# A change to a kernel

A Trainium2 kernel in Tile. Each change is traced through the code before it is run; then its result is given, and at the end why.

## The inputs

From the reference program:

~~~python
D_MODEL = 1024
BATCH = 1
SEQ = 1024
DEPTH = 1
PLE_DIM = 256
ATTN_HEADS = 8
ATTN_KV_HEADS = 2
ATTN_HEAD_DIM = 64
ATTN_GROUPS = ATTN_HEADS // ATTN_KV_HEADS
WINDOW = 128
ATTN_BLOCK = 128
ROPE_THETA = 10000.0
DN_HEADS = 4
DN_HEAD_DIM = 128
DN_CONV = 4
DN_CHUNK = 64
D_FF = 4 * D_MODEL
EPS = 1e-6
ATTN_Q = ATTN_HEADS * ATTN_HEAD_DIM
ATTN_KV = ATTN_KV_HEADS * ATTN_HEAD_DIM
DN_W = DN_HEADS * DN_HEAD_DIM
MIX_WIDTH = ATTN_Q + DN_W
SPLIT_SIZES = (ATTN_Q, ATTN_KV, ATTN_KV, DN_W, DN_W, DN_W, DN_W, DN_HEADS, DN_HEADS)
D_IN = sum(SPLIT_SIZES)
CONV_CH = 3 * DN_W
D_MIX = D_MODEL
POOL_WINDOWS = (2, 4, 8, 16)
POOL_GROUPS = len(POOL_WINDOWS)
POOL_CH = 64
POOL_WIDTH = POOL_GROUPS * POOL_CH
MAX_WIN = max(POOL_WINDOWS)
HGRN_WIDTH = D_MIX - POOL_WIDTH
HGRN_HEAD_DIM = 128
HGRN_HEADS = HGRN_WIDTH // HGRN_HEAD_DIM
CHUNK = 64
D_FF_2 = 4 * D_MODEL
RMS_EPS = 1e-5
IN_WIDTH = POOL_WIDTH + 4 * HGRN_WIDTH
_drawn_inputs = setup_inputs
def setup_inputs(seed=0):
    out = dict(first_inputs(seed))
    for name, value in second_inputs(seed + 1).items():
        if name != "x":
            out[name + "_2"] = value
    return out
def setup_inputs(seed=0):
    import zlib
    import numpy as np
    out = dict(_drawn_inputs(seed))
    spreads = {}
    factors = {'norm_mix': 3.431,
     'dn_norm': 5.731,
     'sinks': 64.0,
     'norm_mlp': 8.507,
     'norm_ple': 200.0,
     'p': 6.068,
     'w_ple_gate': 8.0,
     'w_ple_proj': 6.09}
    for name, (base, spread) in spreads.items():
        noise = np.random.default_rng([zlib.crc32(name.encode()), seed]).standard_normal(out[name].shape)
        drawn = base * np.exp(spread * noise) if base else spread * noise
        out[name] = __import__('jax').numpy.asarray(drawn.astype(out[name].dtype))
    for name, factor in factors.items():
        out[name] = (out[name] * factor).astype(out[name].dtype)
    return out
~~~

## The kernel

This version passes the check below. Parts that the changes do not touch are left out, as marked.

~~~python
import numpy as np
from contextlib import ExitStack
import concourse.bass as bass
import concourse.tile as tile
from concourse import mybir
from concourse._compat import with_exitstack
F32 = mybir.dt.float32
F32R = mybir.dt.float32r
I32 = mybir.dt.int32
ACTF = mybir.ActivationFunctionType
ALU = mybir.AluOpType
AX = mybir.AxisListType
S = 1024
D = 1024
KD = D // 128
H = 512
NC = S // 128
COLS = {}
_n = 0
for _name, _w in [
    ("norm_mix", 8), ("norm_mlp", 8), ("norm_ple", 8), ("norm_final", 8), ("norm_mix_2", 8),
    ("norm_mlp_2", 8), ("final_2", 8), ("conv", 48), ("dn_norm", 1), ("hgrn_g", 6), ("lb", 6),
    ("pool_scale", 2), ("a_log", 4), ("dt_bias", 4), ("sinks", 8), ("pool_inv", 2),
]:
    COLS[_name] = (_n, _n + _w)
    _n += _w
NSMALL = _n
CC = {}
_n = 0
for _name, _w in [
    ("ident", 128), ("ones", 128), ("perm", 128), ("triu", 128), ("slow", 128), ("masks", 7 * 128),
    ("amask", 256), ("sel", 8), ("pool_first", 32),
]:
    CC[_name] = (_n, _n + _w)
    _n += _w
NCONST, NFIRST = _n, 384
TAPS = None
BK = {}
@with_exitstack
def block_kernel(ctx: ExitStack, tc: tile.TileContext, A):
    nc = tc.nc
    V, SC, G, PE = nc.vector, nc.scalar, nc.gpsimd, nc.tensor
    const = ctx.enter_context(tc.tile_pool(name="const", bufs=1))
    pt = ctx.enter_context(tc.tile_pool(name="pt", bufs=2))
    pw = ctx.enter_context(tc.tile_pool(name="pw", bufs=3))
    pu = ctx.enter_context(tc.tile_pool(name="pu", bufs=32))
    ph = ctx.enter_context(tc.tile_pool(name="ph", bufs=1))
    pd = ctx.enter_context(tc.tile_pool(name="pd", bufs=1))
    psm = ctx.enter_context(tc.tile_pool(name="psm", bufs=2, space=bass.MemoryType.PSUM))
    psx = ctx.enter_context(tc.tile_pool(name="psx", bufs=2, space=bass.MemoryType.PSUM))
    dram = ctx.enter_context(tc.tile_pool(name="dram", bufs=1, space=bass.MemoryType.DRAM))
    def tl(pool, tag, bufs, w=H, dt=F32):
        return pool.tile([128, w], dt, tag=tag, name=tag, bufs=bufs)
    def tt(tag):
        return tl(pt, tag, TBUFS[tag])
    def ty(i):
        return tl(ph, f"y{i}", NY[i])
    def tz():
        return tl(ph, "z", NZ)
    def tx():
        return tl(ph, "x", NX, H + 3)
    def td(role, lane, dt=F32):
        return tl(pd, f"{role}{lane}", 2 if role == "tmp" else 1, dt=dt)
    turn = [0, 0, 0]
    def nxt(i, n):
        turn[i] = (turn[i] + 1) % n
        return turn[i]
    def tr(dt=F32):
        i = nxt(0, 24)
        return td(ROLES[i // 3], i % 3, dt)
    def th(h, k):
        i = HTAGS[h][k]
        return tx()[:, 0:H] if i == "x" else tz() if i == "z" else ty(int(i))
    def tu():
        return pu.tile([128, H], F32R, tag="u", name="u")
    def mmps():
        return psm.tile([128, H], F32, tag="m", name="m")
    def axps(lane=None):
        lane = nxt(1, 3) if lane is None else lane
        return psx.tile([128, H], F32, tag=f"x{lane}", name=f"x{lane}")
    def sm(w, tag):
        return tl(pt, tag, 3, w)
    def tap(name, t):
        if TAPS is not None and name in TAPS:
            nc.sync.dma_start(out=TAPS[name], in_=t)
    smalls = const.tile([128, NSMALL], F32, name="smalls")
    nc.scalar.dma_start(out=smalls, in_=A["smalls"])
    consts = [const.tile([128, n], F32, name=f"consts{i}") for i, n in enumerate((NFIRST, NCONST - NFIRST))]
    def small(name, i=0, n=1):
        a = COLS[name][0] + i
        return smalls[:, a:a + n]
    def cst(name):
        a, b = CC[name]
        return consts[0][:, a:b] if b <= NFIRST else consts[1][:, a - NFIRST:b - NFIRST]
    ident, ones, triu, slow = cst("ident"), cst("ones"), cst("triu"), cst("slow")
    def mask(l):
        return cst("masks")[:, l * 128:(l + 1) * 128]
    def b4(ap, n=4):
        return ap.unsqueeze(1).to_broadcast([128, n, 128])
    def g4(t, n=4):
        return t.rearrange("p (a b) -> p a b", a=n)
    def col4(ap3):
        return ap3.to_broadcast([128, ap3.shape[1], 128])
    def odd(t, l, n=1):
        if n == 1:
            return t.rearrange("p (n x b) -> p n x b", x=2, b=1 << l)[:, :, 1]
        return t.rearrange("p (c n x b) -> p c n x b", c=n, x=2, b=1 << l)[:, :, :, 1]
    def odd4(ap, l):
        a = odd(ap, l)
        return a.unsqueeze(1).to_broadcast([128, 4] + list(a.shape[1:]))
    def half4(t, l):
        return t[:, 0:256].rearrange("p (c n b) -> p c n b", c=4, b=1 << l)
    def hs(h):
        return slice(h * H, (h + 1) * H)
    def cs(c):
        return slice(c * 128, (c + 1) * 128)
    def split(src, hi, lo, eng=V):
        SC.copy(hi, src)
        eng.tensor_tensor(lo, src, hi.bitcast(F32), ALU.subtract)
    early = []
    def load_w(src, queue=nc.sync):
        if early and queue is nc.sync:
            return early.pop(0)
        raw = tl(pw, "wr", 2, 1024)[:, :src.shape[-1]]
        queue.dma_start(out=raw, in_=src)
        hi, lo = [tl(pw, t, 3, 1024, F32R)[:, :src.shape[-1]] for t in ("wh", "wl")]
        split(raw, hi, lo)
        return hi, lo
    def acc(ps, w, off, x):
        whi, wlo = w
        for k, (xh, xl) in enumerate(x):
            s = slice(off + k * 128, off + (k + 1) * 128)
            PE.matmul(ps, whi[:, s], xh, start=(k == 0), stop=False)
            PE.matmul(ps, whi[:, s], xl, start=False, stop=False)
            PE.matmul(ps, wlo[:, s], xh, start=False, stop=(k == len(x) - 1))
    def rsqrt(v, r, a):
        V.tensor_scalar(r.bitcast(I32), v.bitcast(I32), 1, None, ALU.arith_shift_right)
        V.tensor_scalar(r.bitcast(I32), r.bitcast(I32), -1.0, float(0x5F3759DF), ALU.mult, ALU.add)
        for _ in range(3):
            V.tensor_tensor(a, r, r, ALU.mult)
            V.scalar_tensor_tensor(a, v, -0.5, a, ALU.mult, ALU.mult)
            V.scalar_tensor_tensor(r, a, 1.5, r, ALU.add, ALU.mult)
        return r
    def rms(x, eps, r=None):
        a = tt("ac")
        SC.activation(a, x[0], ACTF.Square)
        for k in range(1, KD):
            sq = tt("sq")
            if r is not None and k % 2:
                G.tensor_tensor(sq, x[k], x[k], ALU.mult)
            else:
                SC.activation(sq, x[k], ACTF.Square)
            V.tensor_tensor(a, a, sq, ALU.add)
        yield
        ps = axps()
        for c in range(4):
            PE.matmul(ps[:, c:c + 1], a[:, cs(c)], ones[:, 0:1], start=True, stop=True)
        v, r, w = sm(4, "v4"), sm(4, "r4") if r is None else r, sm(4, "a4")
        V.tensor_scalar(v, ps[:, 0:4], 1.0 / D, eps, ALU.mult, ALU.add)
        rsqrt(v, r, w)
        d = tt("ac")
        V.tensor_tensor(g4(d), b4(ident), col4(r.unsqueeze(2)), ALU.mult)
        yield
        ps = axps()
        PE.matmul(ps, ones, d, start=True, stop=True)
        return ps
    def scaled(x, g, r):
        u = []
        for k in range(KD):
            f = tt("f")
            V.scalar_tensor_tensor(f, x[k], g[:, k:k + 1], r, ALU.mult, ALU.mult)
            hi, lo = tu(), tu()
            split(f, hi, lo, G if k % 2 else V)
            u.append((hi, lo))
        return u
    def normed(x, g, eps):
        return scaled(x, g, (yield from rms(x, eps)))
    def proj(u, srcs, evac, halves=(0, 1), head=0, tail=0, between=None, per=1):
        n = len(srcs)
        two = lambda a, b: [range(i, min(i + 2, b)) for i in range(a, b, 2)]
        steps = [(g, (h,)) for h in halves for g in two(0, head)]
        steps += [(g, halves) for g in two(head, n - tail)]
        steps += [(g, (h,)) for h in halves for g in two(n - tail, n)]
        for g, hv in steps:
            ws = [load_w(srcs[i]) for i in g]
            for h in hv:
                for i, w in zip(g, ws):
                    for m in range(per):
                        ps = mmps()
# ... lines 190 to 195 left out
    def run(*tasks):
        for t in tasks:
            for _ in t:
                pass
    def value(task):
        while True:
            try:
                next(task)
            except StopIteration as e:
                return e.value
    beside = []
    def tick():
        for t in beside[:]:
            if next(t, "end") == "end":
                beside.remove(t)
    def aside(task):
        next(task)
        beside.append(task)
    def weave(tasks, fill=None, rate=1.0):
        tasks, live, due = list(tasks), {}, 0.0
# ... lines 216 to 230 left out
    def mix_new(name):
        return {"d": dram.tile([D, S], F32, name=name), "u": {}, "done": set()}
    def mix_out(mix, i, h, f, direct):
        mix["done"].add((h, i))
        if direct:
            hi, lo = tu(), tu()
            split(f, hi, lo)
            mix["u"][h, i] = (hi, lo)
        else:
            nc.sync.dma_start(out=mix["d"][cs(i), hs(h)], in_=f)
    def mix_in(mix, h, rows):
        x = []
        for i in rows:
            if (h, i) not in mix["u"]:
                f = tt("f")
                nc.sync.dma_start(out=f, in_=mix["d"][cs(i), hs(h)])
                hi, lo = tu(), tu()
                split(f, hi, lo)
                mix["u"][h, i] = (hi, lo)
            x.append(mix["u"][h, i])
        return x
    def mixed(mix, h, rows):
        while not all((h, i) in mix["done"] for i in rows):
            yield
    def out_first(mix, rows, W, per, src, dst, *halves):
        n = [0]
        def ev(i, h, ps):
            n[0] += 1
            f = tt(("sq", "ac")[n[0] % 2])
            nc.sync.dma_start(out=f, in_=src[cs(i), hs(h)])
            V.tensor_tensor(f, ps, f, ALU.add)
            nc.sync.dma_start(out=dst[cs(i), hs(h)], in_=f)
        x = {}
        for h in halves:
            yield from mixed(mix, h, rows)
            x[h] = mix_in(mix, h, rows)
        yield from proj(x, W, ev, halves, per=per)
    def out_last(mix, rows, W, per, src, h):
        def ev(i, h, ps):
            x = th(h, i)
            nc.sync.dma_start(out=x, in_=src[cs(i), hs(h)])
            V.tensor_tensor(x, ps, x, ALU.add)
            hh[h][i] = x
        yield from mixed(mix, h, rows)
        yield from proj({h: mix_in(mix, h, rows)}, W, ev, (h,), per=per)
    def head_out(lane, new, o, eps, gcol, gate, mix, i, h, direct, row=None):
        sq = new()
        SC.activation(sq, o, ACTF.Square)
        v, r, a = sm(4, "hv"), sm(4, "hr"), sm(4, "ha")
        V.tensor_reduce(v, g4(sq), AX.X, ALU.add)
        if row is not None:
            V.tensor_tensor(v, v, row, ALU.mult)
# ... lines 283 to 285 left out
        if row is not None:
            V.tensor_tensor(r, r, row, ALU.mult)
        G.tensor_tensor(g4(o), g4(o), col4(r.unsqueeze(2)), ALU.mult)
        yield
        ps = axps(lane)
        for c in range(4):
            PE.transpose(ps[:, cs(c)], o[:, cs(c)], ident)
        f = new()
        V.scalar_tensor_tensor(f, ps, gcol, gate, ALU.mult, ALU.mult)
        mix_out(mix, i, h, f, direct)
    class Parts(list):
        def __init__(self, f):
            self.f, self.task = f, [None, None]
        def __call__(self):
            def go(h):
                self.append((yield from self.f(h)))
            h = self.task.index(None)
            self.task[h] = go(h)
            aside(self.task[h])
        def __getitem__(self, h):
            if len(self) <= h:
                run(*self.task[:h + 1])
            return list.__getitem__(self, h)
    def norm(gname, eps):
        return Parts(lambda h: normed(hh[h], small(gname, 0, KD), eps))
    xs, hm = dram.tile([D, S], F32, name="xs"), dram.tile([D, S], F32, name="hm")
# ... lines 312 to 314 left out
    r8 = const.tile([128, NC], F32, name="r8")
    def start(h):
        for k in range(KD):
            t = th(h, k)
            nc.sync.dma_start(out=t, in_=A["xT"][cs(k), hs(h)])
            xx[h].append(t)
        for k in range(KD):
            hi, lo, g = tu(), tu(), small("norm_mix", k)
            SC.activation(hi, xx[h][k], ACTF.Copy, scale=g)
            V.scalar_tensor_tensor(lo, xx[h][k], g, hi.bitcast(F32), ALU.mult, ALU.subtract)
            xg[h].append((hi, lo))
        Rs[h] = td("b", 1 + h)
        SC.copy(Rs[h], value(rms(xx[h], 1e-6, r8[:, 4 * h:4 * h + 4])))
    early += [load_w(A["w_in"][16 + i], nc.scalar) for i in range(2)]
    nc.scalar.dma_start(out=consts[0], in_=A["consts"][:, 0:NFIRST])
    start(0)
    nc.scalar.dma_start(out=consts[1], in_=A["consts"][:, NFIRST:])
    ba = const.tile([128, 64], F32, name="ba")
    ba3 = ba.rearrange("p (c x) -> p c x", c=NC)
    wba = const.tile([128, 128], F32R, name="wba")
# ... lines 335 to 338 left out
    SC.copy(w3[:, :, 0:8], r3)
    V.tensor_tensor(w3[:, :, 8:16], r3, w3[:, :, 0:8].bitcast(F32), ALU.subtract)
    def gates_in(h):
        ps = mmps()
# ... lines 343 to 348 left out
        for c in range(4):
            PE.matmul(baT[:, c * 8:c * 8 + 8], baF[0:16, cs(c)], cst("sel")[0:16, :], start=True, stop=True)
        V.tensor_tensor(
            ba3[:, 4 * h:4 * h + 4], baT[:, 0:32].rearrange("p (c x) -> p c x", c=4),
            r8[:, 4 * h:4 * h + 4].unsqueeze(2).to_broadcast([128, 4, 8]), ALU.mult,
        )
    def attn_in():
# ... lines 356 to 358 left out
        def rope_in(h):
            for t, n in ((cosT, "cos"), (sinT, "sin")):
                nc.scalar.dma_start(out=t[h], in_=A[n][:, hs(h)])
                G.tensor_tensor(t[h], t[h], Rs[h], ALU.mult)
        def ev(i, h, ps):
# ... lines 364 to 367 left out
            if i < 5:
                PE.matmul(pp, cst("perm"), x, start=True, stop=True)
                t = tt("r")
                V.tensor_tensor(t, pp, sinT[h], ALU.mult)
                G.tensor_tensor(x, x, cosT[h], ALU.mult)
                G.tensor_tensor(d, x, t, ALU.add)
            else:
                for c in range(4):
                    PE.transpose(pp[:, cs(c)], x[:, cs(c)], ident)
                V.tensor_tensor(g4(d), g4(pp), col4(r8[:, 4 * h:4 * h + 4].unsqueeze(2)), ALU.mult)
        rope_in(0)
        t = proj(xg, [A["w_in"][16 + i] for i in range(6)], ev, head=6)
        for i in range(XB):
            next(t)
        start(1)
        rope_in(1)
        for i in range(6 - XB):
            next(t)
        gates_in(0)
        u[0] = scaled(xx[0], small("norm_mix", 0, KD), Rs[0])
        run(t)
        gates_in(1)
        u[1] = scaled(xx[1], small("norm_mix", 0, KD), Rs[1])
        return dst[:4], dst[4], dst[5]
    qkv = attn_in()
    def c3(name, w=32):
        t = const.tile([128, w], F32, name=name)
        return t, t.rearrange("p (c x) -> p c x", x=4)
    beta, beta3 = c3("beta")
    tmp, tmp3 = c3("tmp")
    SC.activation(beta3, ba3[:, :, 0:4], ACTF.Sigmoid)
    xa, xa3 = c3("xa")
    V.tensor_tensor(xa3, ba3[:, :, 4:8], small("dt_bias", 0, 4).unsqueeze(1).to_broadcast([128, NC, 4]), ALU.add)
    ea = const.tile([128, 4], F32, name="ea")
    SC.activation(ea, small("a_log", 0, 4), ACTF.Exp)
    SC.activation(tmp, xa, ACTF.Abs)
    SC.activation(tmp, tmp, ACTF.Exp, scale=-1.0)
    zz, _ = c3("zz")
    V.tensor_scalar(zz, tmp, 2.0, None, ALU.add)
    V.reciprocal(zz, zz)
    V.tensor_tensor(zz, zz, tmp, ALU.mult)
    z2, _ = c3("z2")
    V.tensor_tensor(z2, zz, zz, ALU.mult)
    V.tensor_scalar(tmp, z2, 1.0 / 17, 1.0 / 15, ALU.mult, ALU.add)
    for i in (13, 11, 9, 7, 5, 3, 1):
        V.tensor_tensor(tmp, tmp, z2, ALU.mult)
        V.tensor_scalar(tmp, tmp, 1.0 / i, None, ALU.add)
    V.scalar_tensor_tensor(tmp, tmp, 2.0, zz, ALU.mult, ALU.mult)
    V.scalar_tensor_tensor(tmp, xa, 0.0, tmp, ALU.max, ALU.add)
    gg, gg3 = c3("gg")
    V.tensor_tensor(gg3, tmp3, ea.unsqueeze(1).to_broadcast([128, NC, 4]), ALU.mult)
    V.tensor_scalar(gg, gg, -1.0, None, ALU.mult)
    ps = axps()
    PE.matmul(ps[:, 0:32], triu, gg, start=True, stop=True)
    PE.matmul(ps[:, 32:64], slow, gg, start=True, stop=True)
    PE.matmul(ps[:, 64:96], ones, gg, start=True, stop=True)
    dec, dec3 = c3("dec", 96)
    SC.activation(dec, ps[:, 0:96], ACTF.Exp)
    eG3, ekd3, dl3 = dec3[:, 0:8], dec3[:, 8:16], dec3[:, 16:24]
    neg, neg3 = c3("neg")
    V.tensor_scalar(neg, dec[:, 0:32], -1.0, None, ALU.mult)
    tap("gg", gg)
    tap("beta", beta)
    def attn(lane, qr, kr, vT, n, kv):
        blocks = [n] if n == 0 else [n - 1, n]
        nb = len(blocks)
        w = nb * 128
        r = slice(kv * 64, kv * 64 + 64)
        am = cst("amask")[:, 256 - w:256].unsqueeze(1).to_broadcast([128, 2, w])
        po = axps(lane)
        for jj in range(2):
            ps = axps(lane)
            p3 = ps[:, :2 * w].rearrange("p (j k) -> p j k", j=2)
            for i in range(2):
                q = qr[2 * jj + i][n // 4][r, cs(n % 4)]
                if n % 4 == 0:
                    for b, m in enumerate(blocks):
                        PE.matmul(p3[:, i, cs(b)], q, kr[m // 4][r, cs(m % 4)], start=True, stop=True)
                else:
                    PE.matmul(p3[:, i], q, kr[n // 4][r, (n % 4 - 1) * 128:(n % 4 + 1) * 128], start=True, stop=True)
            e = td("ab"[jj], lane)
            e3 = e[:, :2 * w].rearrange("p (j k) -> p j k", j=2)
            V.tensor_tensor(e3, p3, am, ALU.add)
            yield
            m, nm, den, s2 = sm(2, "am"), sm(2, "an"), sm(2, "ad"), sm(2, "as")
            sk = small("sinks", kv * 4 + 2 * jj, 2)
            V.tensor_reduce(m, e3, AX.X, ALU.max)
            V.tensor_tensor(m, m, sk, ALU.max)
            V.tensor_scalar(nm, m, -1.0, None, ALU.mult)
            for i in range(2):
                SC.activation(e3[:, i], e3[:, i], ACTF.Exp, bias=nm[:, i:i + 1], accum_out=s2[:, i:i + 1])
            V.tensor_tensor(den, sk, m, ALU.subtract)
            SC.activation(den, den, ACTF.Exp)
            V.tensor_tensor(den, den, s2, ALU.add)
# ... lines 462 to 466 left out
            for q in range(nb):
                for i in range(2):
                    PE.transpose(pp[:, cs(2 * q + i)], e3[:, i, cs(q)], ident)
            pT = td("tmp", lane)
            SC.copy(pT[:, :2 * w], pp[:, :2 * w])
            yield
            for q, m in enumerate(blocks):
                b = (m % 4) * 128 + kv * 64
                PE.matmul(po[r, jj * 256:jj * 256 + 256], vT[m // 4][:, b:b + 64],
# ... lines 476 to 483 left out
    tails = const.tile([128, 36], F32, name="tails")
    V.memset(tails, 0.0)
    def delta_in(j, h):
        y = []
        z = tz()
        def ev(i, h, ps):
# ... lines 490 to 502 left out
            for s in (1, 2, 3):
                V.scalar_tensor_tensor(t, x[:, 3 - s:3 - s + H], cw(3 - s), t, ALU.mult, ALU.add)
            r = tt("r")
            SC.activation(r, t, ACTF.Sigmoid)
            G.tensor_tensor(t, t, r, ALU.mult)
            y.append(t)
        return (y, z), proj(u, [A["w_in"][4 * j + i] for i in range(4)], ev, (h,))
    states = {}
    def delta(lane, j, h, y, z):
# ... lines 512 to 519 left out
        ps = axps(lane)
        for i in range(2):
            sq = td("tmp", lane)
            SC.activation(sq, y[i], ACTF.Square)
            for c in range(4):
                PE.matmul(ps[:, 4 * i + c:4 * i + c + 1], sq[:, cs(c)], ones[:, 0:1], start=True, stop=True)
        n2, rn, w8 = sm(8, "n2"), sm(8, "rn"), sm(8, "w8")
        V.tensor_scalar(n2, ps[:, 0:8], 1e-6, None, ALU.add)
        rsqrt(n2, rn, w8)
        kn, bb, qs = sm(4, "kn"), sm(4, "bb"), sm(4, "qs")
        V.tensor_tensor(kn, n2[:, 4:8], rn[:, 4:8], ALU.mult)
        V.tensor_tensor(bb, rn[:, 4:8], rn[:, 4:8], ALU.mult)
        V.tensor_tensor(bb, bb, flat(beta3), ALU.mult)
        V.tensor_scalar(qs, rn[:, 0:4], 128.0 ** -0.5, None, ALU.mult)
        gt = td("tmp", lane)
        G.tensor_tensor(g4(gt), b4(triu), col4(sl(gg3)), ALU.mult)
        ps = axps(lane)
        PE.matmul(ps, slow, gt, start=True, stop=True)
        dT = td("a", lane)
        SC.activation(dT, ps, ACTF.Exp)
        G.tensor_tensor(g4(dT), g4(dT), b4(triu), ALU.mult)
        yield
        ps = axps(lane)
        for c in range(4):
            PE.matmul(ps[:, cs(c)], kF[:, cs(c)], kF[:, cs(c)], start=True, stop=True)
        U = td("b", lane)
# ... lines 546 to 548 left out
        ps = axps(lane)
# ... lines 550 to 554 left out
        ps = axps(lane)
        for c in range(4):
            PE.transpose(ps[:, cs(c)], U[:, cs(c)], ident)
        L = td("c", lane)
        SC.copy(L, ps)
        X = td("d", lane)
# ... lines 561 to 563 left out
        for l in range(1, 5):
# ... lines 565 to 567 left out
            Y, T = td("a", lane), td("b", lane)
# ... lines 569 to 576 left out
        for l in range(5, 7):
# ... lines 578 to 580 left out
            Y, T = td("a", lane), td("b", lane)
# ... lines 582 to 602 left out
        ps = axps(lane)
# ... lines 604 to 609 left out
        ps = axps(lane)
        for c in range(4):
            PE.transpose(ps[:, cs(c)], vF[:, cs(c)], ident)
        vr = td("tmp", lane)
        V.tensor_tensor(g4(vr), g4(ps), col4(kn.unsqueeze(2)), ALU.mult)
        ps = axps(lane)
        for c in range(4):
# ... lines 617 to 620 left out
        ps = axps(lane)
        for c in range(4):
            PE.matmul(ps[:, cs(c)], X[:, cs(c)], vr[:, cs(c)], start=True, stop=True)
        un = td("g", lane)
        V.tensor_tensor(g4(un), g4(ps), col4(bb.unsqueeze(2)), ALU.mult)
        st = states.get(j)
        c1 = 1 if st is None else 0
        pq = axps(lane)
        for c in range(4):
# ... lines 630 to 637 left out
            if st is None:
                st = tl(ph, f"S{j}", 1, 128)
                SC.copy(st, pk[:, 0:128])
            else:
# ... lines 642 to 650 left out
        r = slice(c1 * 128, H)
        V.tensor_tensor(g4(o[:, r], 4 - c1), g4(pq[:, r], 4 - c1), col4(eG3[:, c0 + c1:c0 + 4, j:j + 1]), ALU.mult)
        V.tensor_tensor(o[:, r], o[:, r], po[:, r], ALU.add)
        yield from head_out(lane, lambda: td("tmp", lane), o, 1e-6, small("dn_norm"), z, mix, 4 + j, h, h == 1 or j >= 2, qs)
    i_ = {}
    def delta_ins(*jh):
        for j, h in jh:
            x, t = delta_in(j, h)
            yield from t
            i_[j, h] = x
    def after(fill, key, make):
        def task(lane):
            while key not in i_:
                next(fill, None)
            yield from make(lane, *i_.pop(key))
        return task
    run(delta_ins((0, 0)))
# ... lines 668 to 672 left out
    def fills():
        yield from delta_ins(*order[3:])
        yield from out_first(mix, range(4), wa, 2, A["xT"], hm, 0, 1)
        yield from out_last(mix, range(4, 8), wb, 2, hm, 0)
        un()
    fill = fills()
    weave([after(fill, jh, lambda lane, *x, jh=jh: delta(lane, *jh, *x)) for jh in order], fill, R1)
    run(out_last(mix, range(4, 8), wb, 2, hm, 1))
    un()
    def taph(name):
        for h in range(2):
            for k in range(KD):
                tap(f"{name}{h}{k}", hh[h][k])
    def mlp(u, up, dn, between, before=None):
        for g in range(8):
            hid = [[], []]
            def ev(i, h, ps):
                hi, lo = tr(F32R), tr(F32R)
                hid[h].append((hi, lo))
                r = tt("r")
                SC.activation(r, ps, ACTF.Relu)
                V.tensor_tensor(r, r, r, ALU.mult)
                split(r, hi, lo)
            run(proj(u, [up[4 * g + i] for i in range(4)], ev, head=UP_HEAD if g == 0 else 0))
            both = [((p,), (0, 1)) for p in range(2)]
# ... lines 698 to 717 left out
    def ple_in():
        def part(src):
            raw, hi, lo = ty(2), tr(F32R), tr(F32R)
            nc.sync.dma_start(out=raw, in_=src)
            split(raw, hi, lo)
            return hi, lo
        for h in range(2):
            pp_[h] += [part(A["pT"][cs(k), hs(h)]) for k in range(2)]
            wp.extend(part(A["w_proj"][2 * h + i]) for i in range(2))
    ug = norm("norm_ple", 1e-6)
    mlp(un, A["w_up"], A["w_down"], ug, ple_in)
    ug()
    taph("h2_")
    def ple_ev(i, h, ps):
        r = tt("r")
        SC.activation(r, ps, ACTF.Sigmoid)
        p2_ = axps()
        acc(p2_, wp[i // 2], (i % 2) * 256, pp_[h])
        V.tensor_tensor(r, r, p2_, ALU.mult)
        G.tensor_tensor(hh[h][i], hh[h][i], r, ALU.add)
    gfm = const.tile([128, KD], F32, name="gfm")
    V.tensor_tensor(gfm, small("norm_final", 0, KD), small("norm_mix_2", 0, KD), ALU.mult)
    g2 = const.tile([128, KD], F32, name="g2")
    V.tensor_tensor(g2, small("norm_final", 0, KD), small("norm_final", 0, KD), ALU.mult)
    v, rr, vw = [const.tile([128, 16], F32, name=f"ms{i}") for i in range(3)]
    def spread(r):
        d = tt("ac")
        V.tensor_tensor(g4(d), b4(ident), col4(r.unsqueeze(2)), ALU.mult)
        yield
        p = axps()
        PE.matmul(p, ones, d, start=True, stop=True)
        return p
    def norms(h):
        sums = [tt("ac"), tt("ac")]
        for k in range(KD):
            sq = tt("sq")
            SC.activation(sq, hh[h][k], ACTF.Square)
            for i, a in enumerate(sums):
                g = g2[:, k:k + 1] if i else 1.0
                if k:
                    V.scalar_tensor_tensor(a, sq, g, a, ALU.mult, ALU.add)
                else:
                    V.tensor_scalar(a, sq, g, None, ALU.mult)
        yield
        ps = axps()
        for i, a in enumerate(sums):
            for c in range(4):
                PE.matmul(ps[:, 4 * i + c:4 * i + c + 1], a[:, cs(c)], ones[:, 0:1], start=True, stop=True)
        v1, v2 = v[:, 8 + 4 * h:12 + 4 * h], v[:, 4 * h:4 * h + 4]
        V.tensor_scalar(v1, ps[:, 0:4], 1.0 / D, 1e-6, ALU.mult, ALU.add)
        V.tensor_scalar(v2, ps[:, 4:8], 1.0 / D, None, ALU.mult)
        V.scalar_tensor_tensor(v2, v1, 1e-5, v2, ALU.mult, ALU.add)
        now = slice(4, 16) if h else slice(0, 4)
        rsqrt(v[:, now], rr[:, now], vw[:, now])
        return scaled(hh[h], gfm, (yield from spread(rr[:, 4 * h:4 * h + 4])))
    def keep():
        for h in range(2):
            r = yield from spread(rr[:, 8 + 4 * h:12 + 4 * h])
            for k in range(KD):
                V.scalar_tensor_tensor(hh[h][k], hh[h][k], small("norm_final", k), r, ALU.mult, ALU.mult)
                nc.scalar.dma_start(out=xs[cs(k), hs(h)], in_=hh[h][k])
                if k % KEEP == KEEP - 1:
                    yield
# ... lines 781 to 783 left out
    lbs = const.tile([128, 6], F32, name="lbs")
    lbm = const.tile([128, 6], F32, name="lbm")
    V.tensor_tensor(lbm, small("lb", 0, 6), small("lb", 0, 6), ALU.subtract)
    SC.activation(lbm, lbm, ACTF.Exp)
    V.reciprocal(lbs, lbm)
    V.tensor_tensor(lbm, lbm, lbs, ALU.mult)
    V.tensor_tensor(lbs, lbm, lbm, ALU.subtract)
    V.tensor_scalar(lbm, lbs, -1.0, 1.0, ALU.mult, ALU.add)
    mix = mix_new("mix2")
    wbd = ty(2)[:, 0:256]
    nc.scalar.dma_start(out=wbd, in_=A["pool_w"])
    def pool_in():
        x = [[tr(), tr()], [tr(), tr()]]
        def ev(i, h, ps):
            SC.copy(x[i][h], ps)
        return x, ev
    def pool_mix(lane, x):
        def add(s, h, w, r=slice(0, 128)):
            o = ty(nxt(2, 3))
            (G if h else V).tensor_tensor(o[r, w:], s[h][r, w:], s[h][r, :H - w], ALU.add)
            if h:
                G.tensor_tensor(o[r, 0:w], s[1][r, 0:w], s[0][r, H - w:], ALU.add)
            else:
                G.tensor_copy(o[r, 0:w], s[0][r, 0:w])
            return o
        for i in range(2):
# ... lines 810 to 814 left out
            for h in range(2):
                t = add(s, h, 8 if i else 2, slice(64, 128))
                SC.copy(t[0:64, :], s[h][0:64, :])
                o.append(t)
                f = 0 if h else 16
                V.scalar_tensor_tensor(t[:, f:], t[:, f:], small("pool_inv", i), x[i][h][:, f:], ALU.mult, ALU.subtract)
                if f:
                    V.tensor_tensor(t[:, 0:f], t[:, 0:f], cst("pool_first")[:, i * 16:(i + 1) * 16], ALU.mult)
                    V.tensor_tensor(t[:, 0:f], t[:, 0:f], x[i][h][:, 0:f], ALU.subtract)
            for h in range(2):
                yield
# ... lines 826 to 830 left out
    def hgrn_in(j):
        t = [[tr() for _ in range(4)] + [tz()] for _ in range(2)]
        def ev(i, h, ps):
# ... lines 834 to 839 left out
            elif i == 2:
                e = ty(0)
                SC.copy(e, ps)
                pp = axps()
                for c in range(4):
                    PE.transpose(pp[:, cs(c)], e[:, cs(c)], ident)
                SC.copy(vT, pp)
            else:
                d = g if i else q
                SC.activation(d, ps, ACTF.Sigmoid)
                V.tensor_tensor(d, ps, d, ALU.mult)
        return t, ev
    states2 = {}
    def hgrn(lane, j, h, q, f, k, vT, g, direct):
        sc = tx()[:, 0:H]
        ps = axps(lane)
        for c in range(4):
            PE.matmul(ps[:, cs(c)], k[:, cs(c)], q[:, cs(c)], start=True, stop=True)
        V.tensor_tensor(g4(sc), g4(ps), b4(ident), ALU.mult)
        yield
        V.tensor_tensor(q, q, f, ALU.mult)
        for l in range(7):
            b = 1 << l
            ps = axps(lane)
            if l < TOP2:
                for c in range(4):
                    PE.matmul(ps[:, c * 64:c * 64 + 64], k[:, cs(c)], odd(q[:, cs(c)], l), start=True, stop=True)
                V.copy_predicated(odd(sc, l, 4), odd4(mask(l).bitcast(I32), l), half4(ps, l))
            else:
                at = [(slice(i, i + b), slice(i + b, i + 2 * b)) for i in range(0, 128, 2 * b)]
                for e, o in at:
                    for c in range(4):
                        PE.matmul(ps[e, c * b:c * b + b], g4(k)[:, c, e], g4(q)[:, c, o], start=True, stop=True)
                    SC.copy(g4(sc)[e, :, o], ps[e, :4 * b].rearrange("p (c n) -> p c n", c=4))
            yield
            nb = H // (2 * b)
            q4, k4, f4 = [t.rearrange("p (n x b) -> p n x b", x=2, b=b) for t in (q, k, f)]
            t0, t1 = f4[:, :, 0, b - 1:b], f4[:, :, 1, b - 1:b]
            V.tensor_tensor(q4[:, :, 1], q4[:, :, 1], t0.to_broadcast([128, nb, b]), ALU.mult)
            G.tensor_tensor(k4[:, :, 0], k4[:, :, 0], t1.to_broadcast([128, nb, b]), ALU.mult)
            G.tensor_tensor(t1, t0, t1, ALU.mult)
        ps = axps(lane)
        for c in range(4):
            PE.transpose(ps[:, cs(c)], k[:, cs(c)], ident)
        kT = ty(lane)
        SC.copy(kT, ps)
        yield
        pk = axps(lane)
        for c in range(4):
            PE.matmul(pk[:, cs(c)], kT[:, cs(c)], vT[:, cs(c)], start=True, stop=True)
        states, st, S4 = [], states2.get(j), ty(lane)
        for c in range(4):
            states.append(st)
            new = S4[:, cs(c)]
            if st is None:
# ... lines 895 to 901 left out
        for c in range(4):
            PE.matmul(po[:, cs(c)], sc[:, cs(c)], vT[:, cs(c)], start=True, stop=states[c] is None)
            if states[c] is not None:
                PE.matmul(po[:, cs(c)], q[:, cs(c)], states[c], start=False, stop=True)
        o = ty(lane)
        SC.copy(o, po)
        yield from head_out(lane, lambda: ty(lane), o, 1e-5, small("hgrn_g", j), g, mix, 2 + j, h, direct)
    i_ = {}
    def ins(pool, *js, head=0):
# ... lines 911 to 924 left out
    for _ in t:
# ... lines 926 to 931 left out
    def fills2():
        for j in range(1, 6):
            yield from ins(False, j)
            done.add(j)
        yield from out_first(mix, range(6), wa, 1, xs, hm, 0, 1)
    done = {0}
    def task2(lane, j, h):
        while j not in done:
            next(fill, None)
        yield from hgrn(lane, j, h, *i_.pop((j, h)), j >= 4)
    fill = fills2()
    tasks = [lambda lane, j=j, h=h: task2(lane, j, h) for j in range(6) for h in range(2)]
    tasks.insert(POOL_AT, lambda lane: pool_mix(lane, *i_.pop("pool")))
    weave(tasks, fill, R5)
    run(out_last(mix, range(6, 8), wb, 4, hm, 0))
    un()
    run(out_last(mix, range(6, 8), wb, 4, hm, 1))
    un()
    taph("h5_")
    def final(h):
        r = yield from rms(hh[h], 1e-5)
        for k in range(KD):
            t = hh[h][k]
            V.scalar_tensor_tensor(t, t, small("final_2", k), r, ALU.mult, ALU.mult)
            (nc.sync, nc.scalar)[k % 2 if h else 0].dma_start(out=A["out"][cs(k), hs(h)], in_=t)
    mlp(un, A["w_up_2"], A["w_down_2"], lambda: aside(final(0)))
    run(final(1))
    taph("h6_")
NX, NY, NZ = 3, (4, 3, 3), 4
HTAGS = "xxx0z121", "000zzz21"
XB = 5
TOP2 = 5
ROLES = ("a", "b", "c", "d", "e", "g", "tmp", "tmp")
R5, R1 = 0.6, 0.35
POOL_AT = 2
KEEP = 2
RA = 0.1
WO_TAIL, UP_HEAD, GATE_HEAD, GATE_TAIL, IN2_HEAD = 4, 4, 4, 4, 6
TBUFS = {"sq": 2, "ac": 2, "r": 2, "f": 2}
def _consts():
    c = np.zeros((128, NCONST), np.float32)
    i = np.arange(128)
    def put(name, v):
        c[: v.shape[0], CC[name][0]:CC[name][0] + v.shape[1]] = v
    put("ident", np.eye(128))
    put("ones", np.ones((128, 128)))
    put("triu", i[:, None] <= i[None, :])
    put("slow", i[:, None] > i[None, :])
    put("perm", (i[:, None] ^ 32) == i[None, :])
    ms = []
    for l in range(7):
        b = 1 << l
        same = (i[:, None] // (2 * b)) == (i[None, :] // (2 * b))
        ms.append(same & ((i[:, None] // b) % 2 == 0) & ((i[None, :] // b) % 2 == 1))
    put("masks", np.concatenate(ms, 1))
    prev = np.where(i[None, :] > i[:, None], 0.0, -1e30)
    cur = np.where(i[None, :] <= i[:, None], 0.0, -1e30)
    put("amask", np.concatenate([prev, cur], 1))
    put("sel", (np.arange(16)[:, None] % 8) == np.arange(8)[None, :])
    first = np.zeros((128, 32))
    for t in range(2):
        for half in range(2):
            win = (2, 4, 8, 16)[2 * t + half]
            first[half * 64:half * 64 + 64, t * 16:(t + 1) * 16] = 1.0 / np.minimum(np.arange(16) + 1, win)
    put("pool_first", first)
    return c
def _rope():
    inv = (1.0 / (np.float32(10000.0) ** (np.arange(32, dtype=np.float32) * np.float32(2.0 / 64)))).astype(np.float32)
    ang = (np.arange(S, dtype=np.float32)[:, None] * inv[None, :]).astype(np.float32).astype(np.float64)
    cos, sin = np.cos(ang).T.astype(np.float32), np.sin(ang).T.astype(np.float32)
    return np.concatenate([cos] * 4, 0), np.concatenate([-sin, sin] * 2, 0)
def _pack(w):
    k, n = w.shape
    return w.reshape(k // 128, 128, n // 128, 128).transpose(2, 1, 0, 3).reshape(n // 128, 128, k)
def _pack_part(w, per):
    k, n = w.shape
    w = w.reshape(k // 128, 128, n // 128 // per, per, 128).transpose(2, 1, 3, 0, 4)
    return w.reshape(n // 128 // per, 128, per * k)
def _pack_down(w):
    return w.reshape(8, 4, 128, 4, 2, 128).transpose(0, 3, 2, 4, 1, 5).reshape(32, 128, 1024)
def _cols(v):
    return v.reshape(-1, 128).T
def _arrays(x, p, norm_mix, w_in, conv_w, a_log, dt_bias, dn_norm, sinks, w_o, norm_mlp, w_up, w_down,
# ... lines 1015 to 1027 left out
    cols += [k, v]
    a["w_in"] = _pack(np.concatenate(cols, 1))
    a["w_ba"] = w[:, 2816:2824].reshape(8, 128, 8).transpose(1, 0, 2).reshape(128, 64)
    wo = w_o[0]
    rows = []
    for j in range(4):
        rows += [wo[j * 64:(j + 1) * 64], wo[(4 + j) * 64:(5 + j) * 64]]
    a["w_o"] = np.concatenate([_pack_part(t, 2) for t in (np.concatenate(rows, 0), wo[512:])], 0)
    a["w_up"], a["w_down"] = _pack(w_up[0]), _pack_down(w_down[0])
    a["w_gate"] = _pack(w_ple_gate[0])
# ... lines 1038 to 1040 left out
    for j in range(6):
        cols += [w2[:, 256 + 768 * i + 128 * j:256 + 768 * i + 128 * (j + 1)] for i in range(4)]
    a["w_in_2"] = _pack(np.concatenate(cols, 1))
    a["w_out_2a"], a["w_out_2b"] = _pack_part(w_out_2[0][:768], 1), _pack_part(w_out_2[0][768:], 4)
    a["w_up_2"], a["w_down_2"] = _pack(w_up_2[0]), _pack_down(w_down_2[0])
    bd = np.zeros((128, 256), np.float32)
    for t in range(2):
        for half in range(2):
# ... lines 1049 to 1051 left out
    conv = conv_w[0].reshape(4, 12, 128).transpose(2, 1, 0).reshape(128, 48)
    rep = lambda t: np.broadcast_to(t.reshape(1, -1), (128, t.size))
    inv = np.zeros((128, 2), np.float32)
    inv[:64, 0], inv[64:, 0], inv[:64, 1], inv[64:, 1] = 1 / 2, 1 / 4, 1 / 8, 1 / 16
    a["smalls"] = np.concatenate([
        _cols(norm_mix[0]), _cols(norm_mlp[0]), _cols(norm_ple[0]), _cols(norm_final), _cols(norm_mix_g_2[0]),
        _cols(norm_mlp_g_2[0]), _cols(final_norm_g_2), conv, _cols(dn_norm[0]), _cols(hgrn_norm_g_2[0]),
# ... lines 1059 to 1061 left out
    a["cos"], a["sin"] = _rope()
    return {n: np.ascontiguousarray(t, dtype=np.float32) for n, t in a.items()}
def kernel(**inputs):
    import concourse.bacc as bacc
    from concourse.bass_utils import run_bass_kernel_spmd
    arrays = _arrays(**{n: np.asarray(v) for n, v in inputs.items()})
    nc = bacc.Bacc("TRN2", target_bir_lowering=False, num_devices=1)
    aps = {n: nc.dram_tensor(f"in_{n}", a.shape, F32, kind="ExternalInput").ap() for n, a in arrays.items()}
    aps["out"] = nc.dram_tensor("out_0", (D, S), F32, kind="ExternalOutput").ap()
    with tile.TileContext(nc) as tc:
        block_kernel(tc, aps)
    r = run_bass_kernel_spmd(nc, [{f"in_{n}": a for n, a in arrays.items()}], core_ids=[0])
    return np.ascontiguousarray(r.results[0]["out_0"].T).reshape(1, S, D)
~~~

## The check

Each version is built for the chip and then run in the instruction-level simulator with its race detector on. The run must end, and the outputs must be finite and agree with the reference within bounds. A version can fail by a data race, a semaphore race, a deadlock, NaN or inf, wrong values, a read of memory that it has not written, or a refusal by the build. The simulator fills memory that was never written with NaN and refuses most reads of bytes that still belong to an earlier tile. Tile gives a tile its slot at its first write; tiles of one tag take their slots in the order in which the code first writes them, while other ready work may be reordered; a deadlock over slots is found when the kernel is built.

## Change 1, to the kernel above

~~~diff
--- before.py
+++ after.py
@@ -28,12 +28,12 @@
 CC = {}
 _n = 0
 for _name, _w in [
-    ("ident", 128), ("ones", 128), ("perm", 128), ("triu", 128), ("slow", 128), ("masks", 7 * 128),
+    ("ident", 128), ("perm", 128), ("triu", 128), ("slow", 128), ("masks", 7 * 128),
     ("amask", 256), ("sel", 8), ("pool_first", 32),
 ]:
     CC[_name] = (_n, _n + _w)
     _n += _w
-NCONST, NFIRST = _n, 384
+NCONST, NFIRST = _n, 256
 TAPS = None
 BK = {}
 @with_exitstack
@@ -51,8 +51,8 @@
     dram = ctx.enter_context(tc.tile_pool(name="dram", bufs=1, space=bass.MemoryType.DRAM))
     def tl(pool, tag, bufs, w=H, dt=F32):
         return pool.tile([128, w], dt, tag=tag, name=tag, bufs=bufs)
-    def tt(tag):
-        return tl(pt, tag, TBUFS[tag])
+    def tt(tag, dt=F32):
+        return tl(pt, tag, TBUFS[tag], dt=dt)
     def ty(i):
         return tl(ph, f"y{i}", NY[i])
     def tz():
@@ -78,8 +78,8 @@
     def axps(lane=None):
         lane = nxt(1, 3) if lane is None else lane
         return psx.tile([128, H], F32, tag=f"x{lane}", name=f"x{lane}")
-    def sm(w, tag):
-        return tl(pt, tag, 3, w)
+    def sm(w, tag, dt=F32):
+        return tl(pt, tag, 3, w, dt)
     def tap(name, t):
         if TAPS is not None and name in TAPS:
             nc.sync.dma_start(out=TAPS[name], in_=t)
@@ -92,7 +92,10 @@
     def cst(name):
         a, b = CC[name]
         return consts[0][:, a:b] if b <= NFIRST else consts[1][:, a - NFIRST:b - NFIRST]
-    ident, ones, triu, slow = cst("ident"), cst("ones"), cst("triu"), cst("slow")
+    ident, triu, slow = cst("ident"), cst("triu"), cst("slow")
+    ones_r = const.tile([128, 128], F32R, name="ones")
+    V.memset(ones_r, 1.0)
+    ones = ones_r.bitcast(F32)
     def mask(l):
         return cst("masks")[:, l * 128:(l + 1) * 128]
     def b4(ap, n=4):
@@ -158,11 +161,19 @@
         v, r, w = sm(4, "v4"), sm(4, "r4") if r is None else r, sm(4, "a4")
         V.tensor_scalar(v, ps[:, 0:4], 1.0 / D, eps, ALU.mult, ALU.add)
         rsqrt(v, r, w)
-        d = tt("ac")
-        V.tensor_tensor(g4(d), b4(ident), col4(r.unsqueeze(2)), ALU.mult)
+        return (yield from spread(r))
+    def spread(r):
+        hi, lo = sm(4, "rh", F32R), sm(4, "rl")
+        V.tensor_copy(hi, r)
+        V.tensor_tensor(lo, r, hi.bitcast(F32), ALU.subtract)
+        parts = []
+        for x in (hi.bitcast(F32), lo):
+            parts.append(tt("ac", F32R))
+            V.tensor_tensor(g4(parts[-1]), b4(ident), col4(x.unsqueeze(2)), ALU.mult)
         yield
         ps = axps()
-        PE.matmul(ps, ones, d, start=True, stop=True)
+        for i, x in enumerate(parts):
+            PE.matmul(ps, ones_r, x, start=(i == 0), stop=(i == 1))
         return ps
     def scaled(x, g, r):
         u = []
@@ -394,19 +405,20 @@
         t = const.tile([128, w], F32, name=name)
         return t, t.rearrange("p (c x) -> p c x", x=4)
     beta, beta3 = c3("beta")
+    gg, gg3 = c3("gg")
+    neg, neg3 = c3("neg")
+    dec, dec3 = c3("dec", 96)
     tmp, tmp3 = c3("tmp")
     SC.activation(beta3, ba3[:, :, 0:4], ACTF.Sigmoid)
-    xa, xa3 = c3("xa")
+    xa, xa3, zz, z2 = dec[:, 0:32], dec3[:, 0:8], gg, neg
     V.tensor_tensor(xa3, ba3[:, :, 4:8], small("dt_bias", 0, 4).unsqueeze(1).to_broadcast([128, NC, 4]), ALU.add)
     ea = const.tile([128, 4], F32, name="ea")
     SC.activation(ea, small("a_log", 0, 4), ACTF.Exp)
     SC.activation(tmp, xa, ACTF.Abs)
     SC.activation(tmp, tmp, ACTF.Exp, scale=-1.0)
-    zz, _ = c3("zz")
     V.tensor_scalar(zz, tmp, 2.0, None, ALU.add)
     V.reciprocal(zz, zz)
     V.tensor_tensor(zz, zz, tmp, ALU.mult)
-    z2, _ = c3("z2")
     V.tensor_tensor(z2, zz, zz, ALU.mult)
     V.tensor_scalar(tmp, z2, 1.0 / 17, 1.0 / 15, ALU.mult, ALU.add)
     for i in (13, 11, 9, 7, 5, 3, 1):
@@ -414,17 +426,14 @@
         V.tensor_scalar(tmp, tmp, 1.0 / i, None, ALU.add)
     V.scalar_tensor_tensor(tmp, tmp, 2.0, zz, ALU.mult, ALU.mult)
     V.scalar_tensor_tensor(tmp, xa, 0.0, tmp, ALU.max, ALU.add)
-    gg, gg3 = c3("gg")
     V.tensor_tensor(gg3, tmp3, ea.unsqueeze(1).to_broadcast([128, NC, 4]), ALU.mult)
     V.tensor_scalar(gg, gg, -1.0, None, ALU.mult)
     ps = axps()
     PE.matmul(ps[:, 0:32], triu, gg, start=True, stop=True)
     PE.matmul(ps[:, 32:64], slow, gg, start=True, stop=True)
     PE.matmul(ps[:, 64:96], ones, gg, start=True, stop=True)
-    dec, dec3 = c3("dec", 96)
     SC.activation(dec, ps[:, 0:96], ACTF.Exp)
     eG3, ekd3, dl3 = dec3[:, 0:8], dec3[:, 8:16], dec3[:, 16:24]
-    neg, neg3 = c3("neg")
     V.tensor_scalar(neg, dec[:, 0:32], -1.0, None, ALU.mult)
     tap("gg", gg)
     tap("beta", beta)
@@ -740,13 +749,6 @@
     g2 = const.tile([128, KD], F32, name="g2")
     V.tensor_tensor(g2, small("norm_final", 0, KD), small("norm_final", 0, KD), ALU.mult)
     v, rr, vw = [const.tile([128, 16], F32, name=f"ms{i}") for i in range(3)]
-    def spread(r):
-        d = tt("ac")
-        V.tensor_tensor(g4(d), b4(ident), col4(r.unsqueeze(2)), ALU.mult)
-        yield
-        p = axps()
-        PE.matmul(p, ones, d, start=True, stop=True)
-        return p
     def norms(h):
         sums = [tt("ac"), tt("ac")]
         for k in range(KD):
@@ -861,7 +863,13 @@
         for l in range(7):
             b = 1 << l
             ps = axps(lane)
-            if l < TOP2:
+            if l == 0:
+                p = tt("r")[:, 0:256]
+                pairs = [t.rearrange("p (n x) -> p n x", x=2) for t in (q, k)]
+                V.tensor_tensor(p, pairs[0][:, :, 1], pairs[1][:, :, 0], ALU.mult)
+                PE.matmul(ps[:, 0:256], ones, p, start=True, stop=True)
+                V.copy_predicated(odd(sc, l, 4), odd4(mask(l).bitcast(I32), l), half4(ps, l))
+            elif l < TOP2:
                 for c in range(4):
                     PE.matmul(ps[:, c * 64:c * 64 + 64], k[:, cs(c)], odd(q[:, cs(c)], l), start=True, stop=True)
                 V.copy_predicated(odd(sc, l, 4), odd4(mask(l).bitcast(I32), l), half4(ps, l))
@@ -962,7 +970,7 @@
 XB = 5
 TOP2 = 5
 ROLES = ("a", "b", "c", "d", "e", "g", "tmp", "tmp")
-R5, R1 = 0.6, 0.35
+R5, R1 = 0.7, 0.35
 POOL_AT = 2
 KEEP = 2
 RA = 0.1
@@ -974,7 +982,6 @@
     def put(name, v):
         c[: v.shape[0], CC[name][0]:CC[name][0] + v.shape[1]] = v
     put("ident", np.eye(128))
-    put("ones", np.ones((128, 128)))
     put("triu", i[:, None] <= i[None, :])
     put("slow", i[:, None] > i[None, :])
     put("perm", (i[:, None] ^ 32) == i[None, :])
~~~

### Trace

1. The diff, in order.
 - `CC` loses "ones"; `NFIRST` becomes 256, so the first `consts` tile shrinks and every `CC` offset after ident moves.
 - `tt` and `sm` gain a dtype.
 - `ones_r` is a new [128,128] F32R const tile filled by `V.memset`; `ones` is its F32 view.
 - `rms` ends in a shared `spread`: tags "rh", "rl", two F32R "ac" tiles, two accumulating matmuls in one axps bank.
 - `xa`, `zz`, `z2` become views of `dec`, `gg`, `neg`.
 - The later `spread` goes.
 - `hgrn` level 0 uses a product in an "r" tile and a ones matmul.
 - `R5` goes from 0.6 to 0.7, and `put("ones")` goes.

2. Constant offsets. ident is 0:128, perm 128:256, triu 256:384, slow 384:512, masks from 512. `b <= NFIRST` sends ident and perm to `consts[0]`. For triu the second branch gives `consts[1][:, 0:128]`. The DMAs take `[:, 0:NFIRST]` and `[:, NFIRST:]`, widths matching the tiles. `_consts` writes through the same `CC`, and no printed line still calls `cst("ones")`. During `start(0)` the norm needs only ident and ones; ident is loaded by the earlier DMA and ones by the memset. Offsets agree.

3. `ones_r`: who writes it, and is it legal? `V.memset(ones_r, 1.0)` precedes all uses and covers all 128 columns. 1.0 is exact at any reduced mantissa. The F32 readers use a bitcast, a form the code already applies to `hi`. VectorE already writes F32R through `lo`; a memset into F32R is new, and the Trainium skill does not state a rule for it. It is a 4-byte SBUF write at an aligned start, so only an unseen builder check could object. Small residual.

4. `spread`, values. `hi` is r rounded, `lo = r - hi` in fp32. Each part is ident times one column per block, shape [128,4,128]. Column n of block c has one nonzero, at row n, so the ones matmul copies it to all rows. The first matmul has start, the second stop, on the same 512 columns: one full 2 KiB bank. Per the Trainium skill's PSUM page, the start matmul clears the bank's bits and overwrites, and the next adds. The result is hi plus rounded lo, an error near fp32 level. Both operands are F32R, as in `acc`. Name scope: `spread` is defined before `start(0)` runs, and `norms` and `keep` find the same function. The yield count is unchanged.

5. Could two "ac" tiles per spread lock a pool of 2? In `rms`, `a` holds one slot; its four matmul readers come before the parts. Part 0 takes the other slot and part 1 takes the slot of `a` once those matmuls finish. In `norms`, both sums are held, and their eight matmuls are also issued before the parts.

6. What if another task writes "ac" while the parts wait across the yield? That write waits for a matmul later in the code, but the matmul needs only already written parts and an axps slot, so it can be reordered ahead. A cycle would need an axps user of that lane, placed between, that depends on the newer "ac" tile. `tick` advances `beside` in list order, so the older norm's matmul comes before the younger one's axps. `Parts.__getitem__` runs task 0 before task 1. `out_first` puts "ac" beside mmps, not axps, and `out_last` uses no "ac". Among printed lines the cycle does not form; the exact ticks in `proj`, `mlp` and `weave` are partly left out.

7. The gate scratch. `xa` lives in dec columns 0:32, and `dec3[:, 0:8]` is [128,8,4], the same bytes. `xa` is last read in the `ALU.max` line, before `SC.activation(dec, ...)`. `zz` in `gg` is last read at `tmp*2*zz`, before `gg3` is written. `z2` in `neg` ends with the loop over 13..1, before `neg` gets its final value. Each overwrite is a dependency on a real tile, which the framework orders. The reads after it see final values.

8. `hgrn` level 0. The needed entries are sc[2n, 2n+1] = sum over d of k[d,2n]·q[d,2n+1]. `pairs[0][:, :, 1]` is q at odd positions, `pairs[1][:, :, 0]` is k at even ones, both [128,256]. For n = 0 the pair is columns 0 and 1; n = 64 is columns 128 and 129, the first pair of chunk 1; n = 255 is 510 and 511. The matmul with `ones` puts the sum in every row of ps columns 0:256. `half4(ps, 0)` is [128,4,64,1], matching `odd(sc, 0, 4)`. Mask 0 at odd column 2n+1 is nonzero only in row 2n, so the replicated values elsewhere are dropped. q already holds q·f and k is still raw, as the old matmul read them; the in-place updates of q and k follow and are ordered after p's read. PSUM columns 256:512 and the unwritten half of "r" are never read.

9. Does p bring an engine or bank fault? VectorE reads two SBUF inputs, both starting at partition 0, and one matmul writes within one bank. copy_predicated on that bank follows by dependency.

10. Could "r" now tie `hgrn` to the fill? `hgrn_in` lines 834-839 are left out and may use "r". If the fill ran more than two j ahead, its `tz` writes (2 per j, `NZ` = 4) would wait on `hgrn`, whose p could stand behind a fill "r" tile. In `hgrn`, a task has about a dozen yields, two tasks per j over three lanes. The fill covers four sources and two halves per j at 0.7. On a per-round reading of the rate, this gives roughly 8 rounds per j for the tasks against about 11 for the fill, so the fill lags. `weave` is partly left out; the suspicion stays unproved.

11. Space. `ones` moves 512 bytes from consts to its own tile; three 128-byte scratch tiles go, and six small "rh"/"rl" slots come. Growth is nil or tiny. The numerics in steps 4 and 8 stay at fp32 level.

12. Forecast. No certain fault emerges. The riskiest new access is the pair of F32R "ac" tiles held across the yield; the line that closes it is `PE.matmul(ps, ones_r, x, ...)`, which needs only data already written. Second is level 0's replicated row, closed by `odd4(mask(l)...)`. Remaining doubt sits on a slot cycle through "r" or "ac", then on the F32R memset. A pass is expected.

Verdict before the run: it passes the check (chance of passing: 80 in 100).

### Result

The version was refused by the build.

~~~text
AssertionError: memset: ap has dtype dt.float32r, which MEMSET cannot write (the compiler back end fails NEFF generation with NCC_IXCG864, an ISA check); memset a float32 bitcast of the access pattern instead, ap.bitcast(dt.float32), which fills it with the constant's float32 bits (a float32r matmul truncates the low 12 mantissa bits of whatever the tile holds)
  line 1079, in kernel: block_kernel(tc, aps)
  line 97, in block_kernel: V.memset(ones_r, 1.0)
~~~

## Trying a fix

The message says that `memset` cannot write an access pattern of dtype `dt.float32r`, and points at line 97, `V.memset(ones_r, 1.0)`. Change 1 creates `ones_r` as a [128, 128] `F32R` const tile and fills it through that dtype; the added memset line sets off the refusal. Step 3 left exactly this builder check open as a small residual. The F32 view `ones` is made only on the next line. The repair can write all 128 columns as float32 while the tile stays `F32R` for `PE.matmul(ps, ones_r, x, ...)`. Making the view first and filling it does both. The constant 1.0 has zero low mantissa bits, so the truncation that the message mentions changes nothing. The other printed memset, on `tails`, writes an F32 tile.

~~~diff
--- before.py
+++ after.py
@@ -95,6 +95,6 @@
     ident, triu, slow = cst("ident"), cst("triu"), cst("slow")
     ones_r = const.tile([128, 128], F32R, name="ones")
-    V.memset(ones_r, 1.0)
     ones = ones_r.bitcast(F32)
+    V.memset(ones, 1.0)
     def mask(l):
         return cst("masks")[:, l * 128:(l + 1) * 128]
~~~

The memset now has an F32 access pattern, the form that the message asks for, over the same bytes, so this refusal goes. No tile or byte of space is added, and both `ones` and `ones_r` read a filled tile. The refusal came before anything else in the kernel was built, so it may have hidden a slot cycle through "ac" or "r", or an overrun of the bounds. The trace found neither certain, so a pass is likelier. Chance of passing: 82 in 100.

The patched version passed the check.

The run confirms that the refusal is gone and that the slot cycle and the bounds, named as risks, do not fail the check; the patched version was not run on a chip. The patch cures the fault and gives up no part of the change. The forecast's "before anything else in the kernel was built" is false: `nc.scalar.dma_start(out=smalls, in_=A["smalls"])` stands before the memset. No other printed memset needs mending.

## Why change 1 failed

The rule that decides the case comes from the message: MEMSET has no legal float32r output, and it is the dtype of the access pattern that counts, not the value written or the bytes covered. Before the change nothing here could meet that rule: "ones" was part of the F32 `consts` tiles, computed by `put("ones", np.ones((128, 128)))` and brought in by DMA, with no memset involved.

On a chip. The build refuses this version, so no program exists and nothing reaches a chip.

The trace in hindsight. Step 3 reached the right line and did not settle it. It leaned on VectorE already writing F32R through `lo`; but that write is a `tensor_tensor`, and legality of one instruction's output dtype does not carry over to another. It also reduced the question to a 4-byte write at an aligned start.

The printed code gave a hint. The printed F32R writes come from `SC.copy`, `SC.activation`, `tensor_tensor`, `scalar_tensor_tensor` or, in the diff's `spread`, `V.tensor_copy`, so no other printed line vouches for a float32r memset. Step 12 then ranked this below a slot cycle.

The values and slot order argued in steps 4 to 8 are consistent with the patched version passing.

To carry over. When a change retypes a tile to float32r, check every instruction that writes it, one by one: a memset through its float32r access pattern is refused, while one through its float32 bitcast is accepted, even though other VectorE instructions may write float32r directly. The bitcast fill keeps the constant's float32 bits, and a float32r matmul truncates the low 12 mantissa bits, so check the constant too.
